# Attention block, PEER expert layer and two gated attention layers

A Trainium2 kernel in Tile, and a series of changes to it. Each change is traced through the code, then its result is given.

Weight pieces are loaded into three `raw` slots, some expert pieces into the halves of a `k16` tile, and split into float32r `hi` and `lo` tiles, `AHEAD` pieces before use. `chunk` multiplies them with split activations through `mm3`, accumulating in PSUM `acc` tiles. Side work such as transposes, attention heads and stores is written as generators; `spawn` queues them, each `tick()` advances every queued task by one step, and `finish()` drives one task to its end. SBUF tiles come from size classes with a fixed number of slots (`k4` has 21, `k16` has one), a tile takes its slot at its first write, and Tile's semaphores order the accesses. The experts chosen by routing are listed in blocks of 128, and a conditional `spill` handles those that the fixed `expert_v` schedule does not cover.

## The inputs

The reference program's inputs, by name, type and shape:

~~~text
x: float32 [1, 256, 2048]
positions: int32 [1, 256]
mix_norm_g: float32 [1, 2048]
w_in: float32 [1, 2048, 11344]
b_forget: float32 [1, 16]
b_gate: float32 [1, 4096]
mla_q_latent_g: float32 [1, 512]
w_q_up: float32 [1, 512, 3072]
mla_kv_latent_g: float32 [1, 512]
w_kv_up: float32 [1, 512, 4096]
mla_q_norm_g: float32 [1, 192]
mla_k_norm_g: float32 [1, 192]
fox_q_norm_g: float32 [1, 128]
fox_k_norm_g: float32 [1, 128]
w_out: float32 [1, 4096, 2048]
ffn_norm_g: float32 [1, 2048]
w_peer_q: float32 [1, 2048, 2048]
peer_sub_keys: float32 [1, 8, 2, 128, 128]
peer_u: float32 [1, 16384, 2048]
peer_v: float32 [1, 16384, 2048]
mem_2: float32 [1, 256, 2048]
w_in_2: float32 [2, 2048, 6672]
a_rel_bias_2: float32 [2, 8, 257]
b_gate_w_2: float32 [2, 16, 256]
b_gate_b_2: float32 [2, 256]
b_norm_g_2: float32 [2, 128]
w_mem_kv_2: float32 [2, 2048, 1024]
w_out_2: float32 [2, 2048, 2048]
ln_g_2: float32 [2, 2048]
ln_b_2: float32 [2, 2048]
~~~

## The kernel

This version passes the check below. Parts that the changes do not touch are left out, as marked.

~~~python
import numpy as np
import concourse.bacc as _bacc
import concourse.bass as bass
import concourse.tile as tile
from concourse import bass_utils, mybir
from concourse._compat import with_exitstack
F = mybir.dt.float32
R = mybir.dt.float32r
B16 = mybir.dt.bfloat16
I32 = mybir.dt.int32
U32 = mybir.dt.uint32
AF = mybir.ActivationFunctionType
OP = mybir.AluOpType
AX = mybir.AxisListType
P = 128
D = 2048
KT = 16
NEG = -1.0e30
EPS = 1e-6
LN_EPS = 1e-5
ALPHA = 4.0 ** 0.25
PI = 3.141592653589793
SLOTS = {"b64": 24, "b512": 6, "k1": 6, "k2": 9, "k4": 21, "k16": 1}
SIZES = {"b64": 64, "b512": 512, "k1": 1024, "k2": 2048, "k4": 4096, "k16": 16384}
RAW_BUFS = 3
SPLIT_BUFS = 3
AHEAD = 2
NE = 16384
A1, B0, NB = 28, 82, 111
@with_exitstack
def tile_kernel(ctx, tc, a, o):
    nc = tc.nc
    ctx.enter_context(tc.manual_schedule())
    ar = ctx.enter_context(tc.tile_pool(name="ar", bufs=1))
    cp = ctx.enter_context(tc.tile_pool(name="cp", bufs=1))
    wp = ctx.enter_context(tc.tile_pool(name="wp", bufs=SPLIT_BUFS))
    dp = ctx.enter_context(tc.tile_pool(name="dp", bufs=1, space=bass.MemoryType.DRAM))
    ps = ctx.enter_context(tc.tile_pool(name="ps", bufs=2, space=bass.MemoryType.PSUM))
    V, S, G, PE = nc.vector, nc.scalar, nc.gpsimd, nc.tensor
    SYNC = mybir.DependencyInfo(mybir.DependencyClass.Sync, mybir.DependencyReason.DATA)
    uid = [0]
    def new(shape, dt=F, cls=None):
        n = 4 if dt != B16 else 2
        for s in shape[1:]:
            n *= s
        if cls is None:
            cls = next(c for c in SIZES if SIZES[c] >= n)
        uid[0] += 1
        return ar.tile(list(shape), dt, tag=cls, bufs=SLOTS[cls], name=f"{cls}_{uid[0]}")
    def const(shape, name, dt=F):
        return cp.tile(list(shape), dt, tag=name, name=name)
    def psum(tag, shape=(P, 512), dt=F):
        uid[0] += 1
        return ps.tile(list(shape), dt, tag=tag, bufs=4 if tag == "acc" else 2, name=f"{tag}_{uid[0]}")
    def row(ap, n, off=0, parts=P):
        return bass.AP(tensor=ap.tensor, offset=off, ap=[[0, parts], [1, n]])
    def load(dst, src, q=None):
        (q or nc.sync).dma_start(dst, src)
    tasks = []
    class Task:
        def __init__(self, gen):
            self.gen, self.done = gen, False
        def step(self):
            if not self.done:
                try:
                    next(self.gen)
                except StopIteration:
                    self.done = True
        def finish(self):
            while not self.done:
                self.step()
    def spawn(gen):
        t = Task(gen)
        tasks.append(t)
        return t
    def tick():
        for t in list(tasks):
            t.step()
            if t.done:
                tasks.remove(t)
    def later(n, fn):
        def gen():
            for _ in range(n):
                yield
            fn()
        return spawn(gen())
    jobs = []
    srcs = []
    raws, splits = {}, {}
# ... lines 90 to 96 left out
    def home(i):
        return srcs[i][3] if len(srcs[i]) > 3 else "raw"
    def load_raw(i):
        if i < len(srcs):
            loaded[0] = i + 1
            ap, kt, n = srcs[i][:3]
            h = home(i)
            live[h].append(i)
            if h == "raw":
                t = wp.tile([P, kt, n], F, tag="raw", bufs=RAW_BUFS, name=f"raw{i}")
            else:
                if not spare:
                    spare["t"] = new([P, 2, 4, 512], cls="k16")
                t = spare["t"][:, h]
            if callable(ap):
# ... lines 112 to 116 left out
    def split(i):
        if i < len(srcs):
# ... lines 119 to 121 left out
            hi = wp.tile([P, kt, n], R, tag="whi", bufs=SPLIT_BUFS, name=f"whi{i}")
            lo = wp.tile([P, kt, n], R, tag="wlo", bufs=SPLIT_BUFS, name=f"wlo{i}")
# ... lines 124 to 127 left out
    def nxt():
        i = pos[0]
        pos[0] += 1
        split(i + AHEAD)
        while loaded[0] < len(srcs) and len(live[home(loaded[0])]) < (RAW_BUFS if home(loaded[0]) == "raw" else 1):
            if callable(srcs[loaded[0]][0]) and "lv" not in st:
                break
            load_raw(loaded[0])
        return splits.pop(i)
    def job(src_list, fn):
        srcs.extend(src_list)
        jobs.append(fn)
    def run():
        for fn in jobs:
            fn()
        while tasks:
            tick()
    def mm3(out, xh, xl, wh, wl, first, last):
        PE.matmul(out, xh, wh, start=first, stop=False)
        PE.matmul(out, xh, wl, start=False, stop=False)
        PE.matmul(out, xl, wh, start=False, stop=last)
    def sel(x, k):
        return x[k // 4][:, k % 4] if isinstance(x, list) else x[:, k]
    def chunk(src_list, xs, after, before=None, n=512):
        def fn():
            if before:
                before()
            xh, xl = xs()
            acc = [psum("acc") for _ in range(2)]
            k0, np_ = 0, len(src_list)
            for pi in range(np_):
                kt = src_list[pi][1]
                hi, lo = nxt()
                for k in range(kt):
                    for tt in range(2):
                        tk = slice(tt * P, tt * P + P)
                        mm3(acc[tt][:, :n], sel(xh, k0 + k)[:, tk], sel(xl, k0 + k)[:, tk], hi[:, k], lo[:, k],
                            pi == 0 and k == 0, pi == np_ - 1 and k == kt - 1)
                k0 += kt
                if pi == np_ - 1:
                    after(acc)
                tick()
        job(src_list, fn)
    def pieces(ap, n=512):
        return [(ap[i], 4, n) for i in range(ap.shape[0])]
# ... lines 173 to 201 left out
    def square_sums(dst, src, scale):
        junk = new([P, src.shape[2]], cls="b512" if src.shape[2] <= 128 else "k2")
        for j in range(src.shape[1]):
            S.activation(junk, src[:, j], AF.Square, scale=scale, accum_out=dst[:, j:j + 1])
    def heads4(ap):
        return ap.rearrange("p (h d) -> p h d", h=4)
# ... lines 208 to 227 left out
    def causal_heads(parts, extra, bias, vt, y):
        prob, probT, rs = {}, {}, {}
        def scores(h):
            pp = parts(h)
            sc = psum("bs", (P, 3, P))
            for q1 in range(2):
                out = sc[:, 1:3].rearrange("p a b -> p (a b)") if q1 else sc[:, 0]
                n = 256 if q1 else P
                for i, (qT, kT) in enumerate(pp):
                    PE.matmul(out, qT[:, q1 * P:(q1 + 1) * P], kT[:, :n], start=i == 0,
                              stop=extra is None and i == len(pp) - 1)
                if extra is not None:
                    extra(h, out, sc[:, 2 if q1 else 0], n)
            src = sc
            if bias is not None:
                src = new([P, 3, P], cls="k2")
                b = bias(h)
                V.tensor_tensor(src[:, 1:3], sc[:, 1:3], b, op=OP.add)
                V.tensor_tensor(src[:, 0], sc[:, 0], b[:, 1], op=OP.add)
            m = new([P, 4])
            pr = new([P, 3, P], cls="k2")
            V.tensor_reduce(m[:, 0:1], src[:, 0], axis=AX.X, op=OP.max, negate=True)
            V.tensor_reduce(m[:, 1:2], src[:, 1:3], axis=AX.XY, op=OP.max, negate=True)
# ... lines 251 to 279 left out
    gm = dp.tile([NE * 256, 1], F, name="gm")
    wd = dp.tile([NE + 1, 256], F, name="wd")
    ls = dp.tile([NE, 1], F, name="ls")
# ... lines 283 to 426 left out
            def gen():
                ss = new([P, 2])
                yield
                square_sums(ss, tok, 1.0)
                r = rstd(ss, 2, 1.0 / 512, EPS)
                yield
                for tt in range(2):
                    V.tensor_scalar(tok[:, tt], tok[:, tt], r[:, tt:tt + 1], None, op0=OP.mult)
                yield
                g = st["g_lat"][:, 0:4] if which == "cq" else st["g_lat"][:, 4:8]
                transposes([[tok[:, tt, b * P:(b + 1) * P] for tt in range(2)] for b in range(4)],
                           evac_split(hi, lo, g))
# ... lines 439 to 455 left out
        def gen():
            yield
            for tt in range(2):
                square_sums(ssk[:, tt:tt + 1], kp[:, tt], 1.0)
                rope(kr[:, tt], kp[:, tt], st["rope_k"], tt, 1)
            yield from log_sigmoid(lf.rearrange("p a b -> p (a b)"), 32)
            yield
            rep3 = new([P, 2, 80])
            V.memset(rep3, 0.0)
            for i in range(3):
                V.tensor_scalar(rep3[:, :, 32 * i:32 * i + 16], lf, -1.0, None, op0=OP.mult)
            yield
            pc = psum("bs", (80, 2, P))
            PE.matmul(pc[:, 0], rep3[:, 0], st["tri"], start=True, stop=True)
            PE.matmul(pc[:, 1], rep3[:, 0], st["ones"], start=True, stop=False)
            PE.matmul(pc[:, 1], rep3[:, 1], st["tri"], start=False, stop=True)
            S.copy(cum, pc.rearrange("p a b -> p (a b)"))
            V.memset(pick, 0.0)
            yield
            V.tensor_copy(cumb, cum)
            V.tensor_sub(cum, cum, cumb)
            V.tensor_copy(cumb[32:64], cum[32:64])
            V.tensor_copy(cumb[64:80], cum[64:80])
            V.tensor_sub(cum[64:80], cum[64:80], cumb[64:80])
            V.tensor_copy(cumb[64:80], cum[64:80])
            for i in range(3):
                V.tensor_copy(pick[32 * i:32 * i + 16], ident[32 * i:32 * i + 16, 32 * i:32 * i + 16])
        spawn(gen())
    yd = dp.tile([8, P, 2, 512], F, name="yd")
# ... lines 485 to 500 left out
        def gen():
            ss = new([P, 8])
            yield
            square_sums(ss, tok.rearrange("p a h d -> p (a h) d"), 1.0)
            if ss0 is not None:
                for tt in range(2):
                    G.tensor_tensor(ss[:, tt * 4:tt * 4 + 4], ss[:, tt * 4:tt * 4 + 4], ss0(tt), op=OP.add)
            r = rstd(ss, 8, inv, EPS)
            yield
            for tt in range(2):
                V.tensor_tensor(tok[:, tt], tok[:, tt], bcast(r[:, tt * 4:tt * 4 + 4], P), op=OP.mult)
            if rope_src is not None:
                rt = new([P, 2, 4, 64])
                for tt in range(2):
                    G.tensor_tensor(rt[:, tt], rope_src(tt), bcast(r[:, tt * 4:tt * 4 + 4], 64), op=OP.mult)
            yield
            def ev(b0, nb, pt):
                if gain is None:
                    S.copy(outT[:, b0:b0 + nb], pt)
                else:
                    S.activation(outT[:, b0:b0 + nb], pt, AF.Copy, scale=gain)
            transposes([[tok[:, tt, h] for tt in range(2)] for h in range(4)], ev)
            if rope_src is not None:
                yield
                transposes([[rt[:, tt, 2 * b:2 * b + 2].rearrange("p a b -> p (a b)") for tt in range(2)]
                            for b in range(2)], lambda b0, nb, pt: V.tensor_copy(ropeT[:, b0:b0 + nb], pt))
# ... lines 527 to 544 left out
            def gen():
                qT, kT = st.pop("fqT" + str(g)), st.pop("fkT" + str(g))
                for t in (st["fq_task"], st["fk_task"]):
                    while not t.done:
                        yield
                y = new([P, 2, 4, P])
                def extra(h, out, diag, n):
                    PE.matmul(out, st["pick"][:, 4 * g + h:4 * g + h + 1].to_broadcast([80, P]), st["cum"][:, :n], start=False, stop=False)
                    PE.matmul(diag, identb, maskb, start=False, stop=True)
                yield from causal_heads(lambda h: [(qT[:, h], kT[:, h])], extra, None, vt, y)
                store_y(4 + g, y)
# ... lines 556 to 563 left out
        def after(acc):
            raw = new([P, 2, 8, 64])
            rot = new([P, 2, 8, 64])
            sq = new([P, 2, 8])
            st["qrot", j], st["qss", j] = rot, sq
            for tt in range(2):
                S.copy(raw[:, tt].rearrange("p h d -> p (h d)"), acc[tt])
            def gen():
                t = [new([P, 8, 64]) for _ in range(2)]
                for tt in range(2):
                    G.tensor_tensor(t[tt], raw[:, tt], raw[:, tt], op=OP.mult)
                yield
                for tt in range(2):
                    V.tensor_reduce(sq[:, tt], t[tt], axis=AX.X, op=OP.add)
                    rope(rot[:, tt], raw[:, tt], st["rope_q"], tt, 8)
            spawn(gen())
# ... lines 580 to 596 left out
            def gen():
                while not (tq.done and tk.done):
                    yield
                y = new([P, 2, 4, P])
                def parts(h):
                    pr = slice(64 * (h % 2), 64 * (h % 2) + 64)
                    return [(qT[:, h], kT[:, h]), (qr[pr, h // 2], kr[pr, h // 2])]
                def extra(h, out, diag, n):
                    PE.matmul(diag, identb, maskb, start=False, stop=True)
                yield from causal_heads(parts, extra, None, vt, y)
                store_y(g, y)
# ... lines 608 to 628 left out
    def gate(c):
# ... lines 630 to 642 left out
            def gen():
                S.activation(z, z, AF.Sigmoid)
                G.tensor_tensor(z, z, y, op=OP.mult)
                yield
                for b0 in (0, 2):
                    yield
                    transposes([[z[:, tt, b * P:(b + 1) * P] for tt in range(2)] for b in range(b0, b0 + 2)],
                               evac_split(hi[:, b0:b0 + 2], lo[:, b0:b0 + 2]))
            st["mT_task", c] = spawn(gen())
        chunk(pieces(w1[13 + c]), xs, after, before=before)
    def wout(kg, first=False, last=False):
        for n in range(4):
            def fn(n=n):
# ... lines 656 to 689 left out
        def gen():
            yield
            junk = new([P, 512])
            for tt in range(2):
                S.activation(junk, xa[:, tt, n * 512:(n + 1) * 512], AF.Square, accum_out=st["x_ss"][:, tt, n:n + 1])
            transposes([[xa[:, tt, (4 * n + b) * P:(4 * n + b + 1) * P] for tt in range(2)] for b in range(4)],
                       evac_split(hi, lo, st["g_ffn"][:, 4 * n:4 * n + 4]))
            if n == 3:
                ss = new([P, 2])
                V.tensor_reduce(ss, st["x_ss"], axis=AX.X, op=OP.add)
                r = rstd(ss, 2, 1.0 / D, EPS)
                rh = const([P, 2], "rh")
                G.tensor_copy(rh, r)
                st["rh"] = rh
                load(xd, xa)
            yield
# ... lines 706 to 725 left out
    xd = dp.tile([P, 2, D], F, name="xd")
# ... lines 727 to 742 left out
    def peer_q(c):
        def after(acc):
# ... lines 745 to 748 left out
            def gen():
                yield
                transposes([[tok[:, tt, b * P:(b + 1) * P] for tt in range(2)] for b in range(4)],
                           lambda b0, nb, pt: S.copy(qT[:, b0:b0 + nb], pt))
                yield
                scs = []
                for tt in range(2):
                    p4 = psum("bs", (P, 4, P))
                    for b in range(4):
                        PE.matmul(p4[:, b], qT[:, b, tt * P:(tt + 1) * P], st["sk"][c // 2][:, 4 * (c % 2) + b],
                                  start=True, stop=True)
                    sc = new([P, 4, P])
                    S.copy(sc, p4)
                    scs.append(sc)
                yield
                for tt in range(2):
                    for b in range(4):
                        top16(slot["s"][:, tt, 4 * c + b], slot["i"][:, tt, 4 * c + b], scs[tt][:, b], P)
                        if b % 2:
                            yield
            st["pq", c] = spawn(gen())
        chunk(pieces(a["w_peer_q"][c]), lambda: st["h2"], after, before=peer_start if c == 0 else None)
    def top16(val, idx, src, n):
        iu = new([P, 16], U32)
# ... lines 773 to 779 left out
    def route():
        for c in range(4):
            while not st["pq", c].done:
                yield
        for tt in range(2):
# ... lines 785 to 788 left out
            for h in range(8):
# ... lines 790 to 800 left out
                V.scalar_tensor_tensor(lo[:, hs], hi[:, hs], -16.0, tp[:, hs], op0=OP.mult, op1=OP.add)
                eqs = [new([P, 2, 16, 16], cls="k2") for _ in range(2)]
                for eq, sel in zip(eqs, (hi, lo)):
                    V.tensor_tensor(eq, sel[:, hs].unsqueeze(3).to_broadcast([P, 2, 16, 16]),
                                    i16.unsqueeze(1).unsqueeze(1).to_broadcast([P, 2, 16, 16]), op=OP.is_equal)
                src = ix.rearrange("p (h c) k -> p h c k", c=2)[:, hs]
                for which, eq in enumerate(eqs):
                    G.tensor_tensor(eq, eq, src[:, :, which].unsqueeze(2).to_broadcast([P, 2, 16, 16]), op=OP.mult)
                yield
                for eq, nm in zip(eqs, ("i1", "i2")):
                    V.tensor_reduce(slot[nm][:, tt, 16 * h0:16 * h0 + 32].rearrange("p (h k) -> p h k", h=2), eq,
                                    axis=AX.X, op=OP.add)
            nm8, sm = new([P, 8]), new([P, 8])
# ... lines 814 to 827 left out
            yield
        while not st["scatter", 1].done:
            yield
        st["list"] = spawn(list_experts())
    def after_all(ins, group):
        for x in group:
            tc.add_manual_dep(ins, x.name, SYNC, reason="all of the group have landed")
    def scatter(key, dst, idx, src, first=()):
        ins = G.indirect_dma_start(dst, bass.IndirectOffsetOnAxis(ap=idx, axis=0), src, None, bounds_check=dst.shape[0] - 1,
                                   oob_is_err=False).ins
        after_all(ins, first)
        tc.declare_no_dep(ins, group=key, reason="distinct rows")
        tc.add_to_no_dep_group(key, ins)
        return ins
    def scatter_gates(tt, ex, au, total):
        while tt and not st["scatter", 0].done:
            yield
        gt, group = slot["gt"][:, tt], []
        for k0 in range(0, P, 4):
# ... lines 847 to 849 left out
            for k in range(k0, k0 + 4):
                group.append(scatter("gates%d_%d" % (tt, k // 16), gm, au[:, k:k + 1], total[:, k:k + 1],
                                     group[k - 16:k] if k % 16 == 0 else ()))
            yield
# ... lines 854 to 857 left out
    def find_hits(tt, pace):
# ... lines 859 to 861 left out
        for c in range(16 + 2 * pace):
            if c < 16:
                gt = new([P, 2, 4, P])
                for i in range(2):
                    after_all(nc.sync.dma_start(gt[:, i], gmt[2 * c + i][:, :, tt * P:tt * P + P]).ins, st["group", tt])
                pend.append(gt)
            if c >= 2 * pace:
                d = c - 2 * pace
# ... lines 870 to 876 left out
    def early_factors():
        early = [c for c in range(32) if ("early", c) in st]
        pend = []
        for j in range(len(early) + 2):
            if j < len(early):
                while early[j] not in stored:
                    yield
                at = new([P, 4, 256])
                load(at, wdt[early[j]])
                pend.append((gates_in(early[j]), at))
            if j >= 2:
                gt, at = pend[j - 2]
                V.tensor_tensor(at, at, gt, op=OP.mult)
                later(1, lambda c=early[j - 2], at=at: load(wdt[c], at))
            yield
    def list_experts():
# ... lines 893 to 912 left out
        for i in range(3):
            PE.matmul(pc[:, i], before, num[:, i:i + 1].to_broadcast([P, P]), start=True, stop=False)
            PE.matmul(pc[:, i], catT[:, i], st["tri"], start=False, stop=i == 0)
            if i:
                n = 0 if i == 1 else 3
                PE.matmul(pc[:, i], st["ones"], num[:, n:n + 1].to_broadcast([P, P]), start=False, stop=True)
        pn = psum("bt", (P, 4))
        PE.matmul(pn, st["ones"], num, start=True, stop=True)
# ... lines 921 to 938 left out
        yield
        V.tensor_scalar(fl[:, 1:2], tot[:, 0:1], float(P * A1), None, op0=OP.is_lt)
        V.tensor_scalar(fl[:, 2:3], tot[:, 3:4], float(P * B0), None, op0=OP.is_gt)
        V.tensor_tensor(tot[:, 3:4], tot[:, 3:4], tot[:, 2:3], op=OP.add)
        V.tensor_scalar(fl[:, 3:4], tot[:, 3:4], float(P * NB), None, op0=OP.is_gt)
        V.tensor_reduce(tot[:, 0:1], fl[:, 1:4], axis=AX.X, op=OP.add)
        V.tensor_copy(flag, tot[:, 0:1])
        st["flag"] = flag
        group = []
        for k in range(P):
            group.append(scatter("list", ls, pu[:, k:k + 1], ids[:, k:k + 1]))
            if k % 4 == 3:
                yield
# ... lines 952 to 954 left out
        lw, lv = new([P, P], U32), new([P, P], U32)
        V.tensor_copy(lw, lt)
        V.tensor_scalar(lt, lt, float(NE - 1), None, op0=OP.min)
        V.tensor_copy(lv, lt)
        st["lw"], st["lv"] = lw, lv
    stored = set()
    def expert_u(c):
        def after(acc):
            tok = new([P, 2, 512])
            for tt in range(2):
                S.activation(tok[:, tt], acc[tt], AF.Copy, scale=st["rh"][:, tt:tt + 1])
            aT = new([P, 4, 256])
            def gen():
                yield
                transposes([[tok[:, tt, b * P:(b + 1) * P] for tt in range(2)] for b in range(4)],
                           lambda b0, nb, pt: S.activation(aT[:, b0:b0 + nb], pt, AF.Gelu))
                yield
                gt = st.pop(("g", c), None)
                if gt is not None:
                    V.tensor_tensor(aT, aT, gt, op=OP.mult)
                yield
                load(wdt[c], aT)
                stored.add(c)
            st["u", c] = spawn(gen())
        def before():
            if "gates" in st:
                st["g", c] = gates_in(c)
            else:
                st["early", c] = True
            if c >= 28:
                mem_tile(c - 28, True)
            if c == 31:
                st["first"] = spawn(first_factors())
        chunk(pieces(a["peer_u"][c]), lambda: st["h2"], after, before=before)
    order = [0, 1]
    half = (B0 - A1) // 2
    for i in range(max(B0 - A1, 1)):
        order.append(A1 + i)
        if i < half:
            order += range(2 + i * (A1 - 2) // half, 2 + (i + 1) * (A1 - 2) // half)
        else:
            n = B0 - A1 - half
            order += range(B0 + (i - half) * (NB - B0 - 3) // n, B0 + (i - half + 1) * (NB - B0 - 3) // n)
    order += range(NB - 3, NB)
    assert sorted(order) == list(range(NB))
    groups = (NB + 3) // 4
    def gather(dst, src, idx):
        G.indirect_dma_start(dst, None, src, bass.IndirectOffsetOnAxis(ap=idx, axis=0), bounds_check=src.shape[0] - 1, oob_is_err=True)
    def rows_of(b):
        return lambda t: gather(t.rearrange("p k n -> p (k n)"), a["peer_v"], st["lv"][:, b:b + 1])
    def factors_in(i):
        if i < NB:
            if i % 4 == 0:
                st["wr", i // 4] = new([P, 4, 256])
            gather(st["wr", i // 4][:, i % 4], wd, st["lw"][:, order[i]:order[i] + 1])
    def factors_split(g):
        if g < groups:
            raw, hi, lo = st.pop(("wr", g)), new([P, 4, 256], R), new([P, 4, 256], R)
            n = len(order[4 * g:4 * g + 4])
            S.copy(hi[:, :n], raw[:, :n])
            V.tensor_sub(lo[:, :n], raw[:, :n], hi[:, :n].bitcast(F))
            st["w", g] = hi, lo
    def first_factors():
        while len(stored) < 32:
            yield
        st["list"].finish()
        st["factors"].finish()
        for i in range(4):
            factors_in(2 * i)
            factors_in(2 * i + 1)
            yield
        factors_split(0)
    def spill():
        st["first"].finish()
        rv = nc.values_load(st["flag"][0:1, 0:1], min_val=0, max_val=3)
        with tc.If(rv > 0):
            rows = new([P, 2, D], cls="k16")
            for tt, blocks in enumerate((range(B0, P), list(range(A1)) + list(range(NB, P)))):
                acc = [psum("acc") for _ in range(4)]
                for i, b in enumerate(blocks):
                    f = new([P, 256])
                    gather(rows[:, i % 2], a["peer_v"], st["lv"][:, b:b + 1])
# ... lines 1037 to 1045 left out
    def expert_v(i):
        b = order[i]
        tiles = [tt for tt in range(2) if (b < B0, b >= A1)[tt]]
        firsts = [order.index(0), min(order.index(x) for x in range(A1, NB))]
        lasts = [max(order.index(x) for x in range(B0)), max(order.index(x) for x in range(A1, NB))]
        def fn():
            if i == 0:
# ... lines 1053 to 1056 left out
            if i % 4 == 2:
                factors_split(i // 4 + 1)
            if i == NB - 8:
                st["xa"] = new([P, 2, D], cls="k16")
                load(st["xa"], xd)
            for tt in tiles:
                acc = st["vacc"][tt]
                h, l = (w[:, i % 4, tt * P:tt * P + P] for w in (wh, wl))
                first, last = i == firsts[tt], i == lasts[tt]
                if last:
                    for n in range(4):
                        mm3(acc[n], h, l, hi[:, n], lo[:, n], first, True)
                    evac(tt, acc)
                else:
                    for n in range(4):
                        PE.matmul(acc[n], h, hi[:, n], start=first, stop=False)
                        PE.matmul(acc[n], h, lo[:, n], start=False, stop=False)
                    for n in range(4):
                        PE.matmul(acc[n], l, hi[:, n], start=False, stop=False)
            tick()
        job([(rows_of(b), 4, 512, i % 5 - 3 if i % 5 >= 3 and 5 <= i < NB - 8 else "raw")], fn)
    def evac(tt, acc):
        xa = st["xa"]
        for n in range(4):
            xc = xa[:, tt, n * 512:(n + 1) * 512]
            V.tensor_tensor(xc, acc[n], xc, op=OP.add)
        if tt:
            for n in range(4):
                x2_ready(n).finish()
            load(xd, xa)
    def mem_tile(j, wide=False):
        if j == 0:
            st["mem"] = (new([P, KT, 256], R, cls="k16") if wide else [], [])
        raw = new([P, 4, 256])
        load(raw, a["memT"][:, 4 * j:4 * j + 4])
        hi, lo = st["mem"][0][:, 4 * j:4 * j + 4] if wide else new([P, 4, 256], R), new([P, 4, 256], R)
        st["mem"][1].append(lo)
        if not wide:
            st["mem"][0].append(hi)
        def make():
            S.copy(hi, raw)
            G.tensor_tensor(lo, raw, hi.bitcast(F), op=OP.subtract)
        later(2, make)
    def x2_ready(n, plain=True):
        if n == 0:
            st["x2"] = ([], [])
        xa, hi, lo = st["xa"], new([P, 4, 256], R), new([P, 4, 256], R)
        st["x2"][0].append(hi)
        st["x2"][1].append(lo)
        def gen():
            for b0 in (0, 2):
                yield
                transposes([[xa[:, tt, (4 * n + b) * P:(4 * n + b + 1) * P] for tt in range(2)]
                            for b in range(b0, b0 + 2)], evac_split(hi[:, b0:b0 + 2], lo[:, b0:b0 + 2]))
            yield
        return spawn(gen())
    def to_heads(key, scale):
        def after(acc):
            tok = new([P, 2, 512])
            outT = new([P, 4, 256])
            st[key] = outT
            for tt in range(2):
                S.activation(tok[:, tt], acc[tt], AF.Copy, scale=scale)
            def gen():
                yield
                transposes([[tok[:, tt, b * P:(b + 1) * P] for tt in range(2)] for b in range(4)],
                           lambda b0, nb, pt: V.tensor_copy(outT[:, b0:b0 + nb], pt))
            st[key + "_task"] = spawn(gen())
        return after
    def to_tokens(key):
        def after(acc):
            vt = new([P, 2, 4, P])
            st[key] = vt
            for tt in range(2):
                S.copy(vt[:, tt].rearrange("p h d -> p (h d)"), acc[tt])
        return after
    def mem_kv(l):
        chunk(pieces(a["w_mem_kv"][l, 0]), lambda: st["mem"], to_heads("memk", 1.0))
        chunk(pieces(a["w_mem_kv"][l, 1]), lambda: st["mem"], to_tokens("memv"))
    def gate_logits(l):
        def after(acc):
            tok = new([P, 2, 16])
            for tt in range(2):
                S.copy(tok[:, tt], acc[tt])
            lg = new([P, 2, 256])
            st["lgs"] = [new([P, 512], R) for _ in range(2)]
            gw, gb = new([16, 256]), new([P, 256])
            load(gw, a["gate_w"][l])
            load(gb, row(a["gate_b"], 256, off=256 * l))
            def gen():
                yield
                pt = psum("bt", (16, 2, P))
                for tt in range(2):
                    PE.transpose(pt[:, tt], tok[:, tt], ident)
                lrT = new([16, 2, P])
                V.tensor_copy(lrT, pt)
                yield
                pl = psum("bs", (P, 2, 256))
                for tt in range(2):
                    PE.matmul(pl[:, tt], lrT[:, tt], gw, start=True, stop=True)
                V.tensor_tensor(lg, pl, gb.unsqueeze(1).to_broadcast([P, 2, 256]), op=OP.add)
                f = lg.rearrange("p a b -> p (a b)")
                yield from log_sigmoid(f, 512)
                lh, ll = st["lgs"]
                S.activation(lh, f, AF.Copy, scale=1.0 / 16)
                V.scalar_tensor_tensor(ll, f, 1.0 / 16, lh.bitcast(F), op0=OP.mult, op1=OP.subtract)
            st["lg_task"] = spawn(gen())
        return after
    def gla_constants(l):
        ws = new([P, 3, 8, P], cls="k16")
        N0, N1, gg = new([P, 8, P], R), new([P, 4, P], R), new([P, P])
        load(ws[:, 1], a["c_levels"])
# ... lines 1169 to 1172 left out
    def gla(l):
# ... lines 1174 to 1179 left out
        def gen():
            S.copy(N0, f)
            S.copy(N1, qf[:, :4])
            while not (tq.done and tl.done):
                yield
            ss = new([P, 2, 4])
            yield
            for hp in range(2):
                kx = new([P, P])
                for tt in range(2):
# ... lines 1190 to 1192 left out
                    for i in range(2):
                        pe = psum("bs", (P, 4, P))
                        N = N1 if i and tt else N0[:, 4 * i:4 * i + 4]
# ... lines 1196 to 1203 left out
                    for e in range(2):
# ... lines 1205 to 1222 left out
                        if tt:
                            PE.matmul(po, ax, vt[:, 0, h], start=True, stop=False)
                        PE.matmul(po, at, vt[:, tt, h], start=not tt, stop=True)
                        S.copy(y[:, tt, h], po)
                        S.activation(at, po, AF.Square, accum_out=ss[:, tt, h:h + 1])
# ... lines 1228 to 1232 left out
    def band(l, g):
# ... lines 1234 to 1238 left out
        def gen():
            while not (tq.done and tk.done):
                yield
            yield from causal_heads(lambda h: [(qT[:, h], kT[:, h])], None, lambda h: bs[:, h], vt, y)
        st["y_task", g] = spawn(gen())
    def memory(l):
        qT, kT, vt = st["mq"], st["memk"], st["memv"]
        tq, tk = st["mq_task"], st["memk_task"]
        y = new([P, 2, 4, P])
        st["y", 3] = y
        def gen():
            while not (tq.done and tk.done):
                yield
            pend = {}
# ... lines 1253 to 1285 left out
    def z_gate(i):
        def after(acc):
            st["y_task", i].finish()
            y = st["y", i]
            z = new([P, 2, 512])
            if i == 0:
                st["yT"] = ([], [])
            hi, lo = new([P, 4, 256], R), new([P, 4, 256], R)
            st["yT"][0].append(hi)
            st["yT"][1].append(lo)
            for tt in range(2):
                S.activation(z[:, tt], acc[tt], AF.Silu)
            G.tensor_tensor(z, z, y.rearrange("p a h d -> p a (h d)"), op=OP.mult)
            def gen():
                yield
                transposes([[z[:, tt, b * P:(b + 1) * P] for tt in range(2)] for b in range(4)], evac_split(hi, lo))
            st["yT_task", i] = spawn(gen())
        return after
    def out2(l):
# ... lines 1305 to 1318 left out
        def scaled(n, tt, pool):
            ag, r, nb = st["norm"]
            gb = st["gb", n]
            xc = st["xa"][:, tt, n * 512:(n + 1) * 512]
            if pool:
                S.activation(xc, xc, AF.Identity, scale=r[:, tt:tt + 1], bias=nb[:, tt:tt + 1])
                G.tensor_tensor(xc, xc, gb[:, 0], op=OP.mult)
                G.tensor_tensor(xc, xc, gb[:, 1], op=OP.add)
            else:
                V.scalar_tensor_tensor(xc, xc, ag[:, tt, 0:1], gb[:, 0], op0=OP.subtract, op1=OP.mult)
                V.scalar_tensor_tensor(xc, xc, r[:, tt:tt + 1], gb[:, 1], op0=OP.mult, op1=OP.add)
            if l == 1:
                load(o[:, tt, n * 512:(n + 1) * 512], xc)
        def gen():
            for n in range(4):
                for tt in range(2):
                    scaled(n, tt, False)
                yield
                x2_ready(n)
            yield
            load(xd, st["xa"])
# ... lines 1340 to 1343 left out
        for n in range(4):
            def fn(n=n):
# ... lines 1346 to 1351 left out
                acc = [psum("acc") for _ in range(2)]
                tail = n == 3 and l == 1
                for pi in range(4):
                    if n == 0:
                        st["yT_task", pi].finish()
                    end = n == 3 and pi == 3
                    if end:
                        norm()
                    w = [(pi,) + nxt()]
                    if tail and pi == 2:
                        held = w
                        continue
                    if tail and pi == 3:
                        w = held + w
                    for tts in ((0,), (1,)) if tail and end else ((0, 1),):
                        for pj, hi, lo in w:
                            for k in range(4):
                                for tt in tts:
                                    tk = slice(tt * P, tt * P + P)
                                    mm3(acc[tt], yh[pj][:, k, tk], yl[pj][:, k, tk], hi[:, k], lo[:, k],
                                        pj == 0 and k == 0, pj == 3 and k == 3)
                        if pi == 3:
                            for tt in tts:
                                add(n, tt, acc)
                                if end:
                                    factors(tt)
                                    if l == 1:
                                        for i, t in ((1, 0), (0, 0), (2, 0)) if tt == 0 else ((3, 0), (1, 1), (0, 1), (2, 1), (3, 1)):
                                            scaled(i, t, i == 1)
                    if end and l == 0:
                        st["ln_task"] = spawn(gen())
                    if n == 1 and l == 0:
                        mem_tile(pi)
                    tick()
            job(pieces(a["w_out_2"][l, n]), fn)
    def layer(l):
        w = a["w2"][l]
        xs2 = lambda: st["x2"]
        def bq_after(acc):
            gate_logits(l)([t[:, 256:272] for t in acc])
            st["bqk"] = new([P, 4, 256])
            to_pairs(acc, 0, 0.125)
        def bk_after(acc):
            to_pairs(acc, 2, 1.0)
        def to_pairs(acc, b, scale):
            tok, outT = new([P, 2, 256]), st["bqk"]
            for tt in range(2):
                S.activation(tok[:, tt], acc[tt][:, 0:256], AF.Copy, scale=scale)
            def gen():
                yield
                transposes([[tok[:, tt, i * P:(i + 1) * P] for tt in range(2)] for i in range(2)],
                           lambda b0, nb, pt: V.tensor_copy(outT[:, b + b0:b + b0 + nb], pt))
            st["bqk_task"] = spawn(gen())
        def bv_after(acc):
            to_tokens("bv")(acc)
            gla(l)
        def av_before(g):
            def f():
                st["a_bias"] = new([P, 4, 2, P])
                load(st["a_bias"], a["a_bias"][l, :, 4 * g:4 * g + 4])
            return f
        def av_after(g):
            def f(acc):
                to_tokens("av")(acc)
                band(l, g)
            return f
        def mq_after(acc):
            to_heads("mq", 128.0 ** -0.5)(acc)
            memory(l)
        def reload():
            st["xa"] = new([P, 2, D], cls="k16")
            load(st["xa"], xd)
        if l == 1:
            mem_kv(l)
            jobs.append(lambda: st["ln_task"].finish())
        chunk(pieces(a["w2q"][l], 272), xs2, bq_after, n=272)
        chunk(pieces(a["w2k"][l], 256), xs2, bk_after, n=256)
        chunk(pieces(w[0]), xs2, bv_after, before=lambda: gla_constants(l))
        for g in range(2):
            chunk(pieces(w[1 + 3 * g]), xs2, to_heads("aq", 128.0 ** -0.5))
            chunk(pieces(w[2 + 3 * g]), xs2, to_heads("ak", 1.0))
            chunk(pieces(w[3 + 3 * g]), xs2, av_after(g), before=av_before(g))
        chunk(pieces(w[7]), xs2, mq_after)
        for i in range(4):
            chunk(pieces(w[8 + i]), xs2, z_gate(i), before=reload if i == 3 else None)
        out2(l)
    for c in range(4):
        peer_q(c)
    jobs.append(lambda: st.__setitem__("route", spawn(route())))
    for c in range(32):
        expert_u(c)
    mem_kv(0)
    jobs.append(spill)
    for i in range(NB):
        expert_v(i)
    for l in range(2):
        layer(l)
    run()
def prep(inp):
    f = lambda n: np.asarray(inp[n])
    d = {}
    x = f("x")[0]
    ca = np.ascontiguousarray
    d["xT"] = ca(x.T.reshape(16, 128, 256).transpose(1, 0, 2))
# ... lines 1456 to 1463 left out
    for g in range(4):
        for j in range(3):
            cols.append(np.arange(o[3 + j] + 512 * g, o[3 + j] + 512 * g + 512))
    cols.append(np.arange(o[7], o[9]))
    d["w1"] = tiles(w[:, np.concatenate(cols)])
    sm = np.concatenate([np.arange(o[1], o[3]), np.arange(o[6], o[7])])
# ... lines 1470 to 1488 left out
    q = np.cumsum([0, 1024, 1024, 1024, 1024, 256, 256, 512, 512, 16, 512, 512])
    r = lambda i, j=0: np.arange(q[i] + 512 * j, q[i] + 512 * j + 512)
    cols = np.concatenate([r(6), r(0), r(1), r(2), r(0, 1), r(1, 1), r(2, 1), r(9), r(3), r(3, 1), r(7), r(10)])
    w = f("w_in_2")
    d["w2"] = np.stack([tiles(w[l][:, cols]) for l in range(2)])
    half = lambda m: ca(m.reshape(2, 4, 4, 128, -1).transpose(0, 1, 3, 2, 4))
    d["w2q"] = half(np.concatenate([w[:, :, q[4]:q[5]], w[:, :, q[8]:q[9]]], 2))
    d["w2k"] = half(w[:, :, q[5]:q[6]])
# ... lines 1497 to 1506 left out
    msk = np.zeros((128, 8, 128), np.float32)
    for s, h in enumerate((64, 32, 16, 8, 4, 2, 1)):
        edge = (ii // (2 * h)) * 2 * h + h - 1
        t, u = ii[:, None], ii[None, :]
# ... lines 1511 to 1522 left out
def kernel(**inputs):
    d = prep(inputs)
    nc = _bacc.Bacc("TRN2", target_bir_lowering=False, num_devices=1)
    aps = {n: nc.dram_tensor(n + "_dram", v.shape, mybir.dt.from_np(v.dtype), kind="ExternalInput").ap()
           for n, v in d.items()}
    out = nc.dram_tensor("out_0_dram", (P, 2, D), F, kind="ExternalOutput").ap()
    with tile.TileContext(nc) as tc:
        tile_kernel(tc, aps, out)
    if not nc.is_finalized():
        nc.finalize()
    r = bass_utils.run_bass_kernel_spmd(nc, [{n + "_dram": v for n, v in d.items()}], core_ids=[0])
    return r.results[0]["out_0_dram"].transpose(1, 0, 2).reshape(1, 256, D)
~~~

## The check

Each version is built for the chip and then run in the instruction-level simulator with its race detector on. The run must end, and the outputs must be finite and agree with the reference within bounds. A version can fail by a data race (a PSUM bank conflict among them), a semaphore race, a deadlock, NaN or inf, wrong values, a read of memory that it has not written, or a refusal by the build. The simulator fills memory that was never written with NaN and refuses most reads of bytes that still belong to an earlier tile. Tile gives a tile its slot at its first write; tiles of one tag take their slots in the order in which the code first writes them, while other ready work may be reordered; a deadlock over slots is found when the kernel is built.

## Change 1, to the kernel above

~~~diff
--- before.py
+++ after.py
@@ -1380,8 +1380,6 @@
                                             scaled(i, t, i == 1)
                     if end and l == 0:
                         st["ln_task"] = spawn(gen())
-                    if n == 1 and l == 0:
-                        mem_tile(pi)
                     tick()
             job(pieces(a["w_out_2"][l, n]), fn)
     def layer(l):
@@ -1422,7 +1420,6 @@
             st["xa"] = new([P, 2, D], cls="k16")
             load(st["xa"], xd)
         if l == 1:
-            mem_kv(l)
             jobs.append(lambda: st["ln_task"].finish())
         chunk(pieces(a["w2q"][l], 272), xs2, bq_after, n=272)
         chunk(pieces(a["w2k"][l], 256), xs2, bk_after, n=256)
~~~

The change drops the `mem_tile(pi)` calls in `out2` for layer 0 and the `mem_kv(l)` call in `layer` for layer 1. Two things are to be checked: whether the `st["memk"]` and `st["memv"]` that `memory(1)` reads hold the projections by `w_mem_kv[1]`, and whether the `k4` slots suffice for every tile first written while those two tiles remain in use.

`memory` takes its keys and values from `st["memk"], st["memv"]`, which `to_heads` and `to_tokens` set inside `mem_kv`. The one call left is `mem_kv(0)`, so `memory(1)` would use projections by `w_mem_kv[0]`: wrong values, late in layer 1. That pair keeps two of the 21 `k4` slots in layer 1, as many as layer 1's own pair would, and twelve `mem_tile` tiles are gone.

An earlier fault comes first. `gen` in `out2(0)` calls `x2_ready(n)`, which only spawns a task; that task yields before its first `transposes`. `gen` is spawned at `n == 3`, `pi == 3`, and one `tick()` follows. In the kernel above, the two four-piece chunks of `mem_kv(1)` then give eight more ticks. Now the next job is `st["ln_task"].finish()`, which steps that generator alone: it creates four new `hi`, `lo` pairs and steps none of their tasks.

The `w2q` chunk runs `mm3` on `sel(xh, 0)` before its first tick. Nothing has written that `k4` tile, so the matmul reads bytes that still belong to an earlier tile.

Verdict: it reads memory that it has not written, or goes out of bounds.

Result: the version read memory that it had not written, or went out of bounds.

~~~text
RuntimeError: Attempt to read data for sbuf tensor k4_1894_21945 (id: 2728) accessed memory that's potentially conflicting with
  - k4_1616_18885 (line 49, id: 2370)
~~~

## Change 2, to the kernel above

This one passes the check and is taken as given; a later change starts from it.

~~~diff
--- before.py
+++ after.py
@@ -1130,9 +1130,21 @@
             for tt in range(2):
                 S.copy(vt[:, tt].rearrange("p h d -> p (h d)"), acc[tt])
         return after
+    md = dp.tile([2, P, 1024], F, name="md")
     def mem_kv(l):
         chunk(pieces(a["w_mem_kv"][l, 0]), lambda: st["mem"], to_heads("memk", 1.0))
         chunk(pieces(a["w_mem_kv"][l, 1]), lambda: st["mem"], to_tokens("memv"))
+        if l:
+            def keep():
+                st["memk_task"].finish()
+                for i, nm in enumerate(("memk", "memv")):
+                    later(1 + i, lambda i=i, t=st[nm]: load(md[i], t.rearrange("p a b -> p (a b)") if i == 0 else
+                                                            t.rearrange("p a h d -> p (a h d)")))
+            jobs.append(keep)
+    def mem_back():
+        st["memk"], st["memv"] = new([P, 4, 256]), new([P, 2, 4, P])
+        load(st["memk"].rearrange("p a b -> p (a b)"), md[0])
+        load(st["memv"].rearrange("p a h d -> p (a h d)"), md[1])
     def gate_logits(l):
         def after(acc):
             tok = new([P, 2, 16])
~~~

## Change 3, to the kernel above

~~~diff
--- before.py
+++ after.py
@@ -26,7 +26,7 @@
 SPLIT_BUFS = 3
 AHEAD = 2
 NE = 16384
-A1, B0, NB = 28, 82, 111
+A1, B0, NB = 31, 76, 105
 @with_exitstack
 def tile_kernel(ctx, tc, a, o):
     nc = tc.nc
~~~

The change sets `A1`, `B0`, `NB` to 31, 76, 105, moving the expert block boundaries and shortening the `expert_v` sequence. Two things are to be checked: whether `flag` and `spill` together account for every listed expert outside the new block ranges, and whether `order`, `firsts`, `lasts`, the factor groups and the `k16` handover at `NB - 8` stay consistent at the new sizes.

`expert_v` gives blocks `b < B0` to token tile 0, now 0 to 75, and `b >= A1` to tile 1, now 31 to 104. `spill` walks `range(B0, P)` for tile 0, and `list(range(A1)) + list(range(NB, P))` for tile 1. Each pair of sets is disjoint and covers all 128 blocks. The three comparisons use the same names: 128·31 = 3968, 128·76 = 9728 and 128·105 = 13440. Any count on the wrong side of its bound (`is_lt` for `A1`, `is_gt` for `B0` and `NB`) therefore makes `flag` nonzero and starts `spill`.

`B0 - A1` is 45 and `half` is 22. `order` collects 2 + 45 + 29 (blocks 2 to 30) + 26 (76 to 101) + 3 = 105 entries, so the `assert` holds. `firsts` are 0 and 2. Block 75 stands at index 99, and `lasts` are 99 and 104. `groups` is 27; the last group is split at `i` = 102 with `n` = 1, its only block. The `k16` home ends with `i` = 94, below `NB - 8` = 97, where `xa` is loaded, and the first `evac` comes at 99. The handover keeps its order.

Verdict: it passes the check.

Result: the version passed the check.

## Change 4, on top of change 2

~~~diff
--- before.py
+++ after.py
@@ -1392,8 +1392,6 @@
                                             scaled(i, t, i == 1)
                     if end and l == 0:
                         st["ln_task"] = spawn(gen())
-                    if n == 1 and l == 0:
-                        mem_tile(pi)
                     tick()
             job(pieces(a["w_out_2"][l, n]), fn)
     def layer(l):
~~~

The change removes the `mem_tile(pi)` calls from `out2` for layer 0, so `mem_kv(1)` takes `st["mem"]` as `expert_u` left it. Two things are to be checked: whether the one `k16` slot can serve `spare["t"]`, `rows` and `st["xa"]` while `st["mem"][0]` awaits its reads in `mem_kv(1)`, and whether the `k4` slots allow the `lo` tiles to stay held that long.

`mem_tile(c - 28, True)` places all four `hi` parts in one `k16` tile, first written by `make` during `expert_u(28)`. With the calls in `out2` gone, `st["mem"]` is never rebuilt, so the last readers of that tile are the matmuls of `mem_kv(1)`, after all of layer 0. `SLOTS` gives `k16` one slot. The first other claimant in the code is `rows`, inside `with tc.If(rv > 0)` in `spill`; `spare["t"]` (first at `i` = 8) and `xa` come later. The block needs the slot at build time, whatever `rv` is when the kernel runs.

The matmuls of `mem_kv(1)` write `psum("acc")` tiles. Inside the same `If` block, `spill` writes `acc` tiles too, earlier in the code, so that tag cannot reach `mem_kv(1)` before the block. The block waits for the `k16` slot, the slot waits for `mem_kv(1)`, and `mem_kv(1)` waits for the block's `acc` tiles.

The four `lo` tiles would keep four of 21 `k4` slots through layer 0. That claim does not decide: the circle already closes at `spill`.

Verdict: it deadlocks.

Result: the version deadlocked.

~~~text
DeadlockException: Deadlock detected!
Tile k16_1413_14545 (needed by I-14544, BassTileConditionalBlock from kernel.py::1030) is waiting for a slot of tag 'k16' of pool 'ar' (bufs=1); all of that tag's slots are held by k16_1355_13433.
If the tiles on a line above must be live at the same time, raise bufs= for their tag or give some of them another tag.
  line 1539, in kernel: with tile.TileContext(nc) as tc:
~~~

## Change 5, to the kernel above

~~~diff
--- before.py
+++ after.py
@@ -1422,7 +1422,6 @@
             st["xa"] = new([P, 2, D], cls="k16")
             load(st["xa"], xd)
         if l == 1:
-            mem_kv(l)
             jobs.append(lambda: st["ln_task"].finish())
         chunk(pieces(a["w2q"][l], 272), xs2, bq_after, n=272)
         chunk(pieces(a["w2k"][l], 256), xs2, bk_after, n=256)
~~~

The change removes the `mem_kv(l)` call at the start of layer 1 and keeps the `mem_tile(pi)` calls in `out2`. Two things are to be checked: whether `memory(1)` reads keys and values that were computed with `w_mem_kv[1]`, and whether the `k4` slots suffice with `st["memk"]` and `st["memv"]` in use until that read.

`mem_tile` still fills `st["mem"]` in `out2(0)`, but nothing multiplies it by `w_mem_kv[1]`. `st["memk"]` and `st["memv"]` keep what `mem_kv(0)` set, so `memory(1)` would read layer 0's keys and values, a wrong result late in layer 1. The pair holds two `k4` slots until that read. Of the twelve `mem_tile` tiles, `raw` and `hi` are last read in `make`, and `lo` has no reader left, so their slots pass on early.

What breaks first is the number of ticks before `w2q`. `ln_task` is spawned at the last piece of `out2(0)`, and one `tick()` takes it to its first `yield`. The removed chunks supplied eight ticks. Now `st["ln_task"].finish()` follows directly; it drives `gen` to its end, while the four `x2_ready(n)` tasks that `gen` spawns stay unstepped. Each needs two steps to reach its first `transposes`.

The `w2q` chunk issues `mm3` on `st["x2"][0][0]` before any tick. That `k4` tile has no earlier write, so its bytes still belong to a previous tile, and the read is refused.

Verdict: it reads memory that it has not written, or goes out of bounds.

Result: the version read memory that it had not written, or went out of bounds.

~~~text
RuntimeError: Attempt to read data for sbuf tensor k4_1906_21969 (id: 2740) accessed memory that's potentially conflicting with
  - k4_1888_21609 (line 49, id: 2696)
~~~
